# Encoder layer with rotary grouped-query attention, neighbourhood attention and gated projection

A Trainium2 kernel in Tile, and a series of changes to it. Each change is traced through the code, then its result is given.

The kernel normalises eight row tiles of x, splits each into high and low fp16 parts, transposes them by DMA into hT, and forms every projection as three fp16 products per chunk summed in PSUM. Thirteen input weight groups and four output groups pass through the two-slot pools wraw and whl, loaded two groups and prepared one group ahead of their use. The first interleave runs 64 units of grouped-query attention with the next projections as side work; the second runs 64 units of neighbourhood attention beside the gate projections, with the PV products a few steps behind the scores. Mixed outputs collect in mixA and mixB and are then split, transposed, projected, added to x and normalised. Semaphores are generated from the recorded accesses of each tile, and a tile whose tag has no free slot waits for an earlier tile's last reader.

## The reference

~~~python
import jax, jax.numpy as jnp
from jax import lax
import numpy as np
D_MODEL = 1024
BATCH = 1
SEQ = 1024
DEPTH = 1
GRID_W = 64
HEAD_DIM = 64
D_MIX = D_MODEL
A_HEADS = 8
A_KV_HEADS = 2
B_HEADS = 8
A_WIDTH = A_HEADS * HEAD_DIM
A_KV_WIDTH = A_KV_HEADS * HEAD_DIM
B_WIDTH = B_HEADS * HEAD_DIM
SPLITS = (A_WIDTH, A_KV_WIDTH, A_KV_WIDTH, A_WIDTH, B_WIDTH, B_WIDTH, B_WIDTH, B_WIDTH)
D_IN = sum(SPLITS)
Q_BLOCK = 128
AXIS_DIM = HEAD_DIM // 2
ROPE_PAIRS = AXIS_DIM // 2
ROPE_THETA = 10000.0
NA_KH = 8
NA_KW = 16
NA_COL_BLOCK = 16
NA_BAND = NA_COL_BLOCK + NA_KW
EPS = 1e-6
kernel_name = "hymba_gqa_axialrope_natten_encoder"
def _rmsnorm(x, gain):
    x32 = x.astype(jnp.float32)
    y = x32 * lax.rsqrt(jnp.mean(x32 * x32, axis=-1, keepdims=True) + EPS)
    return (y * gain.astype(jnp.float32)).astype(x.dtype)
def _axial_rope_tables(seq, dtype):
    t = jnp.arange(seq, dtype=jnp.int32)
    row = (t // GRID_W).astype(jnp.float32)
    col = (t % GRID_W).astype(jnp.float32)
    inv = ROPE_THETA ** (-jnp.arange(ROPE_PAIRS, dtype=jnp.float32) * (2.0 / AXIS_DIM))
    ang_r = row[:, None] * inv[None, :]
    ang_c = col[:, None] * inv[None, :]
    ang = jnp.concatenate([ang_r, ang_r, ang_c, ang_c], axis=-1)
    return jnp.cos(ang)[:, None, :].astype(dtype), jnp.sin(ang)[:, None, :].astype(dtype)
def _rotate_half_axial(x):
    shp = x.shape
    xr = x.reshape(shp[:-1] + (2, 2, ROPE_PAIRS))
    x1 = xr[..., 0, :]
    x2 = xr[..., 1, :]
    return jnp.stack([-x2, x1], axis=-2).reshape(shp)
def _gqa_blocked(q, k, v):
    b, s, h, d = q.shape
    hk = k.shape[2]
    g = h // hk
    nb = s // Q_BLOCK
    qb = q.reshape(b, nb, Q_BLOCK, hk, g, d).transpose(1, 0, 2, 3, 4, 5)
    scale = d ** -0.5
    def block(qi):
        sc = jnp.einsum('bqkgd,bskd->bkgqs', qi, k).astype(jnp.float32) * scale
        p = jax.nn.softmax(sc, axis=-1).astype(v.dtype)
        return jnp.einsum('bkgqs,bskd->bqkgd', p, v)
    o = lax.map(block, qb)
    return o.transpose(1, 0, 2, 3, 4, 5).reshape(b, s, h * d)
def _neighbourhood_attn(q, k, v, rpb):
    b, s, h, d = q.shape
    rows = s // GRID_W
    kh = min(NA_KH, rows)
    n_cb = GRID_W // NA_COL_BLOCK
    qg = q.reshape(b, rows, GRID_W, h, d)
    kg = k.reshape(b, rows, GRID_W, h, d)
    vg = v.reshape(b, rows, GRID_W, h, d)
    c = np.arange(GRID_W)
    col_start = np.clip(c - NA_KW // 2, 0, GRID_W - NA_KW)
    band_start = np.clip(np.arange(n_cb) * NA_COL_BLOCK - NA_KW // 2, 0, GRID_W - NA_BAND)
    band_cols = band_start[:, None] + np.arange(NA_BAND)[None, :]
    qc = c.reshape(n_cb, NA_COL_BLOCK)
    qcs = col_start.reshape(n_cb, NA_COL_BLOCK)
    kc = band_cols[:, None, :]
    col_valid = (kc >= qcs[..., None]) & (kc < qcs[..., None] + NA_KW)
    col_idx = np.clip(kc - qc[..., None] + (NA_KW - 1), 0, 2 * NA_KW - 2)
    rpb_col = rpb[:, :, col_idx]
    mask = jnp.asarray(col_valid[:, :, None, :])
    scale = d ** -0.5
    def row_block(args):
        r, q_row = args
        r0 = jnp.clip(r - kh // 2, 0, rows - kh)
        k_rows = lax.dynamic_slice_in_dim(kg, r0, kh, axis=1)
        v_rows = lax.dynamic_slice_in_dim(vg, r0, kh, axis=1)
        k_band = jnp.take(k_rows, band_cols, axis=2)
        v_band = jnp.take(v_rows, band_cols, axis=2)
        qb = q_row.reshape(b, n_cb, NA_COL_BLOCK, h, d)
        sc = jnp.einsum('bjqhd,bkjchd->bhjqkc', qb, k_band).astype(jnp.float32) * scale
        row_idx = r0 + jnp.arange(kh) - r + (NA_KH - 1)
        bias = rpb_col[:, row_idx].transpose(0, 2, 3, 1, 4)
        sc = jnp.where(mask, sc + bias.astype(jnp.float32), -jnp.inf)
        p = jax.nn.softmax(sc, axis=(-2, -1)).astype(v.dtype)
        o = jnp.einsum('bhjqkc,bkjchd->bjqhd', p, v_band)
        return o.reshape(b, GRID_W, h * d)
    o = lax.map(row_block, (jnp.arange(rows), qg.transpose(1, 0, 2, 3, 4)))
    return o.transpose(1, 0, 2, 3).reshape(b, s, h * d)
def setup_inputs(seed: int = 0) -> dict:
    key = jax.random.key(seed)
    ks = jax.random.split(key, 9)
    x = jax.random.normal(ks[0], (BATCH, SEQ, D_MODEL), jnp.float32)
    norm_gain = 1.0 + 0.02 * jax.random.normal(ks[1], (DEPTH, D_MODEL), jnp.float32)
    w_in = jax.random.normal(ks[2], (DEPTH, D_MODEL, D_IN), jnp.float32) * D_MODEL ** -0.5
    q_norm_a = 1.0 + 0.02 * jax.random.normal(ks[3], (DEPTH, HEAD_DIM), jnp.float32)
    k_norm_a = 1.0 + 0.02 * jax.random.normal(ks[4], (DEPTH, HEAD_DIM), jnp.float32)
    na_rpb = 0.02 * jax.random.normal(ks[5], (DEPTH, B_HEADS, 2 * NA_KH - 1, 2 * NA_KW - 1), jnp.float32)
    w_out = jax.random.normal(ks[6], (DEPTH, D_MIX, D_MODEL), jnp.float32) * D_MIX ** -0.5
    final_norm_gain = 1.0 + 0.02 * jax.random.normal(ks[7], (D_MODEL,), jnp.float32)
    return {"x": x, "norm_gain": norm_gain, "w_in": w_in, "q_norm_a": q_norm_a,
            "k_norm_a": k_norm_a, "na_rpb": na_rpb, "w_out": w_out,
            "final_norm_gain": final_norm_gain}
def reference(x, norm_gain, w_in, q_norm_a, k_norm_a, na_rpb, w_out, final_norm_gain):
    b, s, _ = x.shape
    cos, sin = _axial_rope_tables(s, x.dtype)
    split_at = [int(v) for v in np.cumsum(SPLITS)[:-1]]
    for l in range(DEPTH):
        h = _rmsnorm(x, norm_gain[l])
        proj = h @ w_in[l]
        q_a, k_a, v_a, g_a, q_b, k_b, v_b, g_b = jnp.split(proj, split_at, axis=-1)
        q_a = _rmsnorm(q_a.reshape(b, s, A_HEADS, HEAD_DIM), q_norm_a[l])
        k_a = _rmsnorm(k_a.reshape(b, s, A_KV_HEADS, HEAD_DIM), k_norm_a[l])
        q_a = q_a * cos + _rotate_half_axial(q_a) * sin
        k_a = k_a * cos + _rotate_half_axial(k_a) * sin
        v_a = v_a.reshape(b, s, A_KV_HEADS, HEAD_DIM)
        o_a = _gqa_blocked(q_a, k_a, v_a) * jax.nn.silu(g_a)
        o_b = _neighbourhood_attn(q_b.reshape(b, s, B_HEADS, HEAD_DIM),
                                  k_b.reshape(b, s, B_HEADS, HEAD_DIM),
                                  v_b.reshape(b, s, B_HEADS, HEAD_DIM), na_rpb[l])
        o_b = o_b * jax.nn.silu(g_b)
        mixed = jnp.concatenate([o_a, o_b], axis=-1)
        x = x + mixed @ w_out[l]
    return _rmsnorm(x, final_norm_gain)
_drawn_inputs = setup_inputs
def setup_inputs(seed=0):
    import zlib
    import numpy as np
    out = dict(_drawn_inputs(seed))
    spreads = {}
    factors = {'norm_gain': 8.0,
     'q_norm_a': 8.0,
     'k_norm_a': 8.0,
     'na_rpb': 34.614,
     'final_norm_gain': 8.194}
    for name, (base, spread) in spreads.items():
        noise = np.random.default_rng([zlib.crc32(name.encode()), seed]).standard_normal(out[name].shape)
        drawn = base * np.exp(spread * noise) if base else spread * noise
        out[name] = __import__('jax').numpy.asarray(drawn.astype(out[name].dtype))
    for name, factor in factors.items():
        out[name] = (out[name] * factor).astype(out[name].dtype)
    return out
~~~

## The kernel

This version passes the check below.

~~~python
from contextlib import ExitStack
import numpy as np
import concourse.bass as bass
import concourse.tile as tile
from concourse import mybir
from concourse._compat import with_exitstack
F32 = mybir.dt.float32
F16 = mybir.dt.float16
BF16 = mybir.dt.bfloat16
AF = mybir.ActivationFunctionType
OP = mybir.AluOpType
AX = mybir.AxisListType
PSUM = bass.MemoryType.PSUM
DRAM = bass.MemoryType.DRAM
P = 128
KC = 8
NU = 8
GC = 256
NH = 8
D = 64
NEG = -1.0e38
EPS = 1e-6
LN_P = 14.0 * float(np.log(2.0))
KVA, QA, QB, KB, VB, GA, GB = 0, 1, 3, 5, 7, 11, 9
ROW0 = [min(max(r - 4, 0), 8) for r in range(16)]
@with_exitstack
def kernel_body(ctx: ExitStack, tc: tile.TileContext, x: bass.AP, w: bass.AP, wo: bass.AP,
                              gain_in: bass.AP, gain_out: bass.AP, qk_gain: bass.AP, rpb: bass.AP,
                              rope: bass.AP, colmask: bass.AP, headmask: bass.AP, out: bass.AP):
    nc = tc.nc
    act, dve, pool, pe, sp = nc.scalar, nc.vector, nc.gpsimd, nc.tensor, nc.sync
    const = ctx.enter_context(tc.tile_pool(name="const", bufs=1))
    big = ctx.enter_context(tc.tile_pool(name="big", bufs=1))
    wraw = ctx.enter_context(tc.tile_pool(name="wraw", bufs=2))
    whl = ctx.enter_context(tc.tile_pool(name="whl", bufs=2))
    mixp = ctx.enter_context(tc.tile_pool(name="mixp", bufs=1))
    f2 = ctx.enter_context(tc.tile_pool(name="f2", bufs=5))
    w4 = ctx.enter_context(tc.tile_pool(name="w4", bufs=8))
    st8 = ctx.enter_context(tc.tile_pool(name="st8", bufs=3))
    b6 = ctx.enter_context(tc.tile_pool(name="b6", bufs=2))
    stb = ctx.enter_context(tc.tile_pool(name="stb", bufs=1))
    tiny = ctx.enter_context(tc.tile_pool(name="tiny", bufs=4))
    ps_s = ctx.enter_context(tc.tile_pool(name="ps_s", bufs=2, space=PSUM))
    ps_v = ctx.enter_context(tc.tile_pool(name="ps_v", bufs=2, space=PSUM))
    ps_p = ctx.enter_context(tc.tile_pool(name="ps_p", bufs=2, space=PSUM))
    dram = ctx.enter_context(tc.tile_pool(name="dram", bufs=1, space=DRAM))
    def dap(t, off, ap):
        return bass.AP(tensor=t.tensor, offset=t.offset + off, ap=ap)
    def rows_of(t, u, width, off, n):
        R, j = divmod(u, 4)
        return dap(t, (R * 512 + j * 16) * width + off, [[64 * width, 8], [width, 16], [1, n]])
    ones = const.tile([P, P], F32, name="ones")
    pool.memset(ones, 1.0)
    expo = const.tile([P, 2 * NU], F32, name="expo")
    pool.memset(expo[:, :NU], -0.5)
    pool.memset(expo[:, NU:], 0.5)
    mh = expo[:, :NU]
    gain = const.tile([P, 1024], F32, tag="gain", name="gain_i")
    sp.dma_start(gain, dap(gain_in, 0, [[0, P], [1, 1024]]))
    qkg = const.tile([P, 4, D], F32, name="qkg")
    pool.dma_start(qkg, dap(qk_gain, 0, [[0, P], [D, 4], [1, D]]))
    hm = const.tile([P, 2], F32, name="hm")
    pool.dma_start(hm, headmask)
    raw = {}
    def load_w(g):
        t = wraw.tile([P, KC, GC], F32, tag="raw", name=f"raw{g}")
        src = w[g] if g < 13 else wo[g - 13]
        pool.dma_start(t, src)
        raw[g] = t
    load_w(0)
    load_w(1)
    sm = const.tile([P, 96], F32, name="sm")
    S_, RC, EC = 0, 17, 34
    GX, GXI, GQ, GK, SCA = 51, 52, 53, 54, 55
    SCB, NSB, FB, VF = 56, 58, 60, 62
    G2 = 70
    def col(i, n=1):
        return sm[:, i:i + n]
    dve.tensor_reduce(out=col(GXI), in_=gain, axis=AX.X, op=OP.max, apply_absolute_value=True)
    dve.tensor_scalar(col(GXI), col(GXI), 1e-30, 2.0 ** -10, op0=OP.max, op1=OP.mult)
    dve.reciprocal(col(GX), col(GXI))
    dve.tensor_scalar(gain, gain, col(GX), None, op0=OP.mult)
    for k, dst in ((0, GQ), (2, GK)):
        dve.tensor_reduce(out=col(dst), in_=qkg[:, k, :], axis=AX.X, op=OP.max, apply_absolute_value=True)
        dve.tensor_scalar(col(dst), col(dst), 1e-30, 2.0 ** -12, op0=OP.max, op1=OP.mult)
    dve.tensor_tensor(col(SCA), col(GQ), col(GK), op=OP.mult)
    dve.tensor_scalar(col(SCA), col(SCA), 0.125, None, op0=OP.mult)
    for dst in (GQ, GK):
        dve.reciprocal(col(dst), col(dst))
    for k in range(4):
        dve.tensor_scalar(qkg[:, k, :], qkg[:, k, :], col(GQ if k < 2 else GK), None, op0=OP.mult)
    tabs = stb.tile([P, 4, NU, D], F32, tag="klo", name="tabs")
    for k in range(4):
        pool.dma_start(tabs[:, k], rope[k % 2])
    for k in range(4):
        pool.tensor_tensor(tabs[:, k], tabs[:, k], qkg[:, k:k + 1, :].to_broadcast([P, NU, D]), op=OP.mult)
    hT = [big.tile([P, KC, 1024], F16, tag=f"hT{i}", name=f"hT{i}") for i in range(2)]
    def x_tile(u):
        xt = w4.tile([P, 1024], F32, tag="w", name=f"x{u}")
        sp.dma_start(xt, rows_of(x, u, 1024, 0, 1024))
        hl = w4.tile([P, 2, 1024], F16, tag="w", name=f"xhl{u}")
        t1 = tiny.tile([P, 2], F32, tag="t", name=f"xs{u}")
        act.activation(hl.rearrange("p a b -> p (a b)")[:, :1024].bitcast(BF16), xt, AF.Square, accum_out=t1[:, :1])
        dve.tensor_scalar(t1[:, :1], t1[:, :1], 1.0 / 1024, EPS, op0=OP.mult, op1=OP.add)
        pool.tensor_tensor(t1[:, 1:], t1[:, :1], mh[:, :1], op=OP.pow)
        dve.scalar_tensor_tensor(xt, xt, t1[:, 1:], gain, op0=OP.mult, op1=OP.mult)
        act.activation(hl[:, 0], xt, AF.Copy)
        dve.tensor_tensor(hl[:, 1], xt, hl[:, 0], op=OP.subtract)
        for i in range(2):
            sp.dma_start_transpose(hT[i][:, :, u * P:(u + 1) * P], hl[:, i])
    wp = {}
    def prep_w(g):
        r = raw[g].rearrange("p a b -> p (a b)")
        t = whl.tile([P, 2, KC, GC], F16, tag="whl", name=f"whl{g}")
        hi, lo = t[:, 0], t[:, 1]
        rr = raw[g]
        ss = tiny.tile([P, 1], F32, tag="t", name=f"wss{g}")
        act.activation(hi.bitcast(BF16), rr, AF.Square, accum_out=ss)
        pt = ps_p.tile([P, 512], F32, tag="pj", name=f"pss{g}")
        pe.matmul(pt[:, :1], ones, ss, start=True, stop=True)
        dve.tensor_scalar(ss, pt[:, :1], 2.0 ** -28, 1e-30, op0=OP.mult, op1=OP.add)
        pool.tensor_tensor(col(S_ + g), ss, mh[:, :1], op=OP.pow)
        act.activation(hi, rr, AF.Copy, scale=col(S_ + g))
        dve.scalar_tensor_tensor(lo, rr, col(S_ + g), hi, op0=OP.mult, op1=OP.subtract)
        dve.reciprocal(col(RC + g), col(S_ + g))
        if g < 13:
            dve.tensor_scalar(col(RC + g), col(RC + g), col(GXI), None, op0=OP.mult)
        wp[g] = (hi, lo)
    def fin_scales():
        for hh in range(2):
            t = col(SCB + hh)
            dve.tensor_tensor(t, col(RC + QB + hh), col(RC + KB + hh), op=OP.mult)
            dve.tensor_scalar(t, t, 2.0 ** 28 / 8, None, op0=OP.mult)
            dve.tensor_scalar(col(NSB + hh), t, -1.0, None, op0=OP.mult)
        dve.reciprocal(col(FB, 2), col(SCB, 2))
    def proj(g, u, dst):
        hi, lo = wp[g]
        n = 0
        for k in range(KC):
            for a, b in ((0, hi), (0, lo), (1, hi)):
                pe.matmul(dst, hT[a][:, k, u * P:(u + 1) * P], b[:, k], start=n == 0, stop=n == 23)
                n += 1
    def proj_pair(g, up):
        pt = ps_p.tile([P, 2, GC], F32, tag="pj", name=f"pj{g}_{up}")
        for i in range(2):
            proj(g, 2 * up + i, pt[:, i])
        return pt
    qTa = [st8.tile([P, 4, 1024], F16, tag="st8", name=f"qTa{i}") for i in range(2)]
    kTa = b6.tile([P, 3, 1024], F16, tag="b6", name="kTa")
    va = b6.tile([P, NU, 2, 2, D], F16, tag="b6", name="va")
    mixA = [mixp.tile([P, 512], F32, tag=f"mA{u}", name=f"mA{u}") for u in range(NU)]
    def split_q(stage, i, src_hi, q32, swap, nh):
        a, b = (D, 0) if swap else (0, D)
        return stage[:, i, :, a:a + D], stage[:, i, :, b:b + D]
    def norm_rope(g, up, src, nh, kq):
        n = 2 * nh
        s3 = src.rearrange("p a (h d) -> p a h d", d=D)
        sq = f2.tile([P, 2, nh, D], F32, tag="f2", name=f"sq{g}_{up}")
        act.activation(sq, s3, AF.Square)
        t = tiny.tile([P, 2, NU], F32, tag="t8", name=f"nt{g}_{up}")
        dve.tensor_reduce(out=t[:, 0, :n], in_=sq.rearrange("p a h d -> p (a h) d"), axis=AX.X, op=OP.add)
        dve.tensor_scalar(t[:, 0, :n], t[:, 0, :n], 1.0 / D, col(EC + g), op0=OP.mult, op1=OP.add)
        pool.tensor_tensor(t[:, 1, :n], t[:, 0, :n], mh[:, :n], op=OP.pow)
        qn = f2.tile([P, 2, nh, D], F32, tag="f2", name=f"qn{g}_{up}")
        rs = t[:, 1, :n].rearrange("p (a h) -> p a h", a=2)[:, :, :, None].to_broadcast([P, 2, nh, D])
        dve.tensor_tensor(qn, s3, rs, op=OP.mult)
        C = tabs[:, 2 * kq, 2 * up:2 * up + 2, None, :].to_broadcast([P, 2, nh, D])
        Sn = tabs[:, 2 * kq + 1, 2 * up:2 * up + 2, None, :].to_broadcast([P, 2, nh, D])
        t2 = f2.tile([P, 2, nh, D], F32, tag="f2", name=f"t2{g}_{up}")
        for a, b in ((0, 32), (32, 0)):
            pool.tensor_tensor(t2[:, :, :, a:a + 32], qn[:, :, :, b:b + 32], Sn[:, :, :, a:a + 32], op=OP.mult)
        pool.tensor_tensor(qn, qn, C, op=OP.mult)
        pool.tensor_tensor(qn, qn, t2, op=OP.add)
        return qn
    def eps_c2(g):
        t = col(EC + g)
        dve.reciprocal(t, col(RC + g))
        dve.tensor_tensor(t, t, t, op=OP.mult)
        dve.tensor_scalar(t, t, EPS, None, op0=OP.mult)
    def do_qa(hh, up):
        g = QA + hh
        pt = proj_pair(g, up)
        q = norm_rope(g, up, pt, 4, 0)
        stg = f2.tile([P, 2, 4, P], F16, tag="f2", name=f"qs{g}_{up}")
        a, b = (0, D) if hh == 0 else (D, 0)
        act.activation(stg[:, :, :, a:a + D], q, AF.Copy)
        dve.tensor_tensor(stg[:, :, :, b:b + D], q, stg[:, :, :, a:a + D], op=OP.subtract)
        for i in range(2):
            u = 2 * up + i
            sp.dma_start_transpose(qTa[hh][:, :, u * P:(u + 1) * P], stg[:, i].rearrange("p a b -> p (a b)"))
    def do_kva(up):
        pt = proj_pair(KVA, up)
        k = norm_rope(KVA, up, pt[:, :, :P], 2, 1)
        stg = f2.tile([P, 2, 3, P], F16, tag="f2", name=f"ks_{up}")
        act.activation(stg[:, :, :2, :D], k, AF.Copy)
        act.activation(stg[:, :, :2, D:], k, AF.Copy)
        dve.tensor_tensor(stg[:, :, 2, :].rearrange("p a (h d) -> p a h d", d=D), k, stg[:, :, :2, :D], op=OP.subtract)
        for i in range(2):
            u = 2 * up + i
            sp.dma_start_transpose(kTa[:, :, u * P:(u + 1) * P], stg[:, i].rearrange("p a b -> p (a b)"))
        vs = pt[:, :, P:].rearrange("p a (h d) -> p a h d", d=D)
        act.activation(va[:, 2 * up:2 * up + 2, :, 0, :], vs, AF.Copy, scale=2.0 ** -14)
        for i in range(2):
            dve.scalar_tensor_tensor(va[:, 2 * up + i, :, 1, :], vs[:, i], 2.0 ** -14, va[:, 2 * up + i, :, 0, :],
                                     op0=OP.mult, op1=OP.subtract)
    qTb = [stb.tile([P, 4, 1024], F16, tag=f"qTb{i}", name=f"qTb{i}") for i in range(2)]
    khh = stb.tile([P, NH, 1024], F16, tag="khh", name="khh")
    klo = None
    def do_qb(hh, up):
        pt = proj_pair(QB + hh, up)
        stg = f2.tile([P, 2, 2, 2, 2, D], F16, tag="f2", name=f"qbs{hh}_{up}")
        p4 = pt.rearrange("p a (h e d) -> p a h e d", e=2, d=D)
        for e in range(2):
            act.activation(stg[:, :, :, e, e, :], p4[:, :, :, e, :], AF.Copy, scale=2.0 ** -14)
            for i in range(2):
                dve.scalar_tensor_tensor(stg[:, i, :, e, 1 - e, :], p4[:, i, :, e, :], 2.0 ** -14,
                                         stg[:, i, :, e, e, :], op0=OP.mult, op1=OP.subtract)
        for i in range(2):
            u = 2 * up + i
            sp.dma_start_transpose(qTb[hh][:, :, u * P:(u + 1) * P], stg[:, i].rearrange("p a b c d -> p (a b c d)"))
    khs = {}
    def do_kb(hh, pr, R):
        hi, lo = wp[KB + hh]
        pt = ps_p.tile([P, 512], F32, tag="pj", name=f"kb{hh}_{pr}_{R}")
        n = 0
        for k in range(KC):
            for a, b in ((0, hi), (1, hi), (0, lo)):
                mv = hT[a][:, k, R * 512:(R + 1) * 512].rearrange("p (j r c) -> p r j c", j=4, r=8)
                pe.matmul(pt, b[:, k, pr * P:(pr + 1) * P], mv, start=n == 0, stop=n == 23)
                n += 1
        if R == 0:
            khs[0] = f2.tile([P, 1024], F16, tag="f2", name=f"kh{hh}_{pr}")
        cs = slice(R * 512, (R + 1) * 512)
        kh = khs[0][:, cs]
        act.activation(kh, pt, AF.Copy, scale=2.0 ** -14)
        pp = 2 * hh + pr
        dve.scalar_tensor_tensor(klo[:, pp, cs], pt, 2.0 ** -14, kh, op0=OP.mult, op1=OP.subtract)
        if R == 1:
            for e in range(2):
                for half in range(2):
                    pool.dma_start(khh[half * D:(half + 1) * D, 2 * pp + e], khs[0][e * D:(e + 1) * D])
    vscr = dram.tile([1024, 2, 512], F16, name="vscr")
    def do_vb(hh, up):
        pt = proj_pair(VB + hh, up)
        stg = f2.tile([P, 2, 4, 2, D], F16, tag="f2", name=f"vs{hh}_{up}")
        p4 = pt.rearrange("p a (h d) -> p a h d", d=D)
        act.activation(stg[:, :, :, 0, :], p4, AF.Copy, scale=2.0 ** -14)
        for i in range(2):
            dve.scalar_tensor_tensor(stg[:, i, :, 1, :], p4[:, i], 2.0 ** -14, stg[:, i, :, 0, :],
                                     op0=OP.mult, op1=OP.subtract)
            pool.dma_start(rows_of(vscr, 2 * up + i, 1024, hh * 512, 512), stg[:, i].rearrange("p a b c -> p (a b c)"))
    mixB = None
    def do_gb(hh, up):
        pt = proj_pair(GB + hh, up)
        th = f2.tile([P, 2, GC], F32, tag="f2", name=f"thb{hh}_{up}")
        act.activation(th, pt, AF.Tanh, scale=col(G2 + 2 + hh))
        for i in range(2):
            dve.scalar_tensor_tensor(mixB[up][:, i, hh * GC:(hh + 1) * GC], th[:, i], 1.0, pt[:, i],
                                     op0=OP.add, op1=OP.mult)
    def do_ga(hh, up):
        pt = proj_pair(GA + hh, up)
        th = f2.tile([P, 2, GC], F32, tag="f2", name=f"tha{hh}_{up}")
        act.activation(th, pt, AF.Tanh, scale=col(G2 + hh))
        dve.scalar_tensor_tensor(th, th, 1.0, pt, op0=OP.add, op1=OP.mult)
        for i in range(2):
            m = mixA[2 * up + i][:, hh * GC:(hh + 1) * GC]
            dve.scalar_tensor_tensor(m, th[:, i], col(G2 + hh), m, op0=OP.mult, op1=OP.mult)
    pv = {}
    sums = {}
    pts = {}
    def a_qk(hh, u, h):
        s = ps_s.tile([P, 1024], F32, tag="s", name=f"s{hh}_{u}_{h}")
        q = qTa[hh][:, h, u * P:(u + 1) * P]
        for c in range(2):
            cs = slice(c * 512, (c + 1) * 512)
            pe.matmul(s[:, cs], q, kTa[:, hh, cs], start=True, stop=False)
        r0 = hh * D
        for c in range(2):
            cs = slice(c * 512, (c + 1) * 512)
            pe.matmul(s[:, cs], q[r0:r0 + D], kTa[r0:r0 + D, 2, cs], start=False, stop=True)
        if h == 0:
            sums[hh, u] = tiny.tile([P, 4], F32, tag="sum", name=f"sum{hh}_{u}")
        nm = tiny.tile([P, 1], F32, tag="t", name=f"nm{hh}_{u}_{h}")
        dve.tensor_reduce(out=nm, in_=s, axis=AX.X, op=OP.max, negate=True)
        dve.tensor_scalar(nm, nm, col(SCA), LN_P, op0=OP.mult, op1=OP.add)
        hl = w4.tile([P, 2, 1024], F16, tag="w", name=f"p{hh}_{u}_{h}")
        p32 = w4.tile([P, 1024], F32, tag="w", name=f"p32{hh}_{u}_{h}")
        act.activation(hl[:, 0], s, AF.Exp, bias=nm, scale=col(SCA))
        act.activation(p32, s, AF.Exp, bias=nm, scale=col(SCA), accum_out=sums[hh, u][:, h:h + 1])
        dve.tensor_tensor(hl[:, 1], p32, hl[:, 0], op=OP.subtract)
        pt = w4.tile([P, 16, P], F16, tag="w", name=f"pt{hh}_{u}_{h}")
        sp.dma_start_transpose(pt, hl.rearrange("p a b -> p (a b)"))
        pts[hh, u, h] = pt
    def a_pv(hh, u, h):
        if h == 0:
            pv[hh, u] = ps_v.tile([P, NH, D], F32, tag="pv", name=f"pv{hh}_{u}")
        o = pv[hh, u][:, h]
        pt = pts.pop((hh, u, h))
        n = 0
        for kt in range(8):
            for a, b in ((0, 0), (0, 1), (8, 0)):
                pe.matmul(o, pt[:, a + kt], va[:, kt, hh, b, :], start=n == 0, stop=n == 23)
                n += 1
        if h == 3:
            sm4 = sums[hh, u]
            dve.reciprocal(sm4, sm4)
            dve.tensor_scalar(sm4, sm4, col(RC + KVA), 2.0 ** 14, op0=OP.mult, op1=OP.mult)
            dve.tensor_tensor(mixA[u][:, hh * GC:(hh + 1) * GC].rearrange("p (h d) -> p h d", d=D), pv[hh, u][:, :4],
                              sm4[:, :, None].to_broadcast([P, 4, D]), op=OP.mult)
    braw = dram.tile([P, 1440], F32, name="braw")
    bscr = dram.tile([P, 1440], F32, name="bscr")
    def gather_bias():
        for c in range(16):
            sp.dma_start(dap(braw, c * 8 * 1440, [[1440, 8], [32, 45], [1, 32]]),
                         dap(rpb, 15 - c, [[45 * 48, 8], [48, 45], [1, 32]]))
    def build_bias():
        t = tiny.tile([P, 1], F32, tag="t", name="fb")
        dve.tensor_scalar(t, hm[:, :1], col(FB), None, op0=OP.mult)
        dve.scalar_tensor_tensor(t, hm[:, 1:], col(FB + 1), t, op0=OP.mult, op1=OP.add)
        for i in range(2):
            cs = slice(i * 720, (i + 1) * 720)
            b = w4.tile([P, 720], F32, tag="w", name=f"bu{i}")
            m = w4.tile([P, 720], F32, tag="w", name=f"bm{i}")
            pool.dma_start(b, braw[:, cs])
            pool.dma_start(m, colmask[:, cs])
            dve.scalar_tensor_tensor(b, b, t, m, op0=OP.mult, op1=OP.add)
            pool.dma_start(bscr[:, cs], b)
    bias = {}
    def new_bias(R):
        for i in range(2):
            bias[R, i] = b6.tile([P, 4, 384], F32, tag="b6", name=f"bias{R}_{i}")
            pool.memset(bias[R, i], NEG)
    def load_bias(R, ty, hh):
        b = bias[R, hh]
        tt = {0: 2, 1: 1, 2: 0}[ty]
        for r in range(8):
            ra = 8 * R + r
            d0 = ROW0[ra] - ra + 7
            o0 = (ROW0[ra] - 4 * R) * 32
            pool.dma_start(b[r * 16:(r + 1) * 16, :, o0:o0 + 256],
                           dap(bscr, hh * 4 * 1440 + tt * 480 + d0 * 32, [[8 * 1440, 16], [1440, 4], [1, 256]]))
    vt = {}
    def load_v(R, j):
        t = st8.tile([P, 3, NH, 2, D], F16, tag="st8", name=f"v{R}_{j}")
        bs = min(max(16 * j - 8, 0), 32)
        for c in range(3):
            pool.dma_start(t[:, c].rearrange("p a b c -> p (a b c)"),
                           dap(vscr, ((4 * R + 4 * c) * 64 + bs) * 1024, [[64 * 1024, 4], [1024, 32], [1, 1024]]))
        vt[R, j] = t
    def b_qk(R, j, h):
        u = 4 * R + j
        hh, h4i = divmod(h, 4)
        bs = min(max(16 * j - 8, 0), 32)
        s = ps_s.tile([P, 384], F32, tag="s", name=f"sb{u}_{h}")
        q = qTb[hh][:, h4i, u * P:(u + 1) * P]
        r0 = (h % 2) * D
        def win(a):
            return a.rearrange("p (r c) -> p r c", c=64)[:, 4 * R:4 * R + 12, bs:bs + 32]
        pe.matmul(s, q, win(khh[:, h]), start=True, stop=False)
        pe.matmul(s, q[r0:r0 + D], win(klo[r0:r0 + D, h // 2]), start=False, stop=True)
        if h == 0:
            sums["b", u] = tiny.tile([P, NH], F32, tag="sumb", name=f"sumb{u}")
        th = w4.tile([P, 2, 384], F32, tag="w", name=f"t{u}_{h}")
        t = th[:, 0]
        hl = th[:, 1].bitcast(F16).rearrange("p (a b) -> p a b", a=2)
        mx = tiny.tile([P, 1], F32, tag="t", name=f"mx{u}_{h}")
        dve.tensor_tensor_reduce(out=t, in0=s, in1=bias[R, hh][:, h4i], scale=1.0, scalar=-3e38,
                                 op0=OP.add, op1=OP.max, accum_out=mx)
        dve.tensor_scalar(mx, mx, col(NSB + hh), LN_P, op0=OP.mult, op1=OP.add)
        act.activation(hl[:, 0], t, AF.Exp, bias=mx, scale=col(SCB + hh))
        act.activation(t, t, AF.Exp, bias=mx, scale=col(SCB + hh), accum_out=sums["b", u][:, h:h + 1])
        dve.tensor_tensor(hl[:, 1], t, hl[:, 0], op=OP.subtract)
        pt = f2.tile([P, 6, P], F16, tag="f2", name=f"ptb{u}_{h}")
        sp.dma_start_transpose(pt, hl.rearrange("p a b -> p (a b)"))
        pts["b", u, h] = pt
    def b_pv(R, j, h):
        u = 4 * R + j
        if h == 0:
            pv["b", u] = ps_v.tile([P, NH, D], F32, tag="pv", name=f"pvb{u}")
        o = pv["b", u][:, h]
        pt = pts.pop(("b", u, h))
        n = 0
        for c in range(3):
            for a, b in ((0, 0), (0, 1), (3, 0)):
                pe.matmul(o, pt[:, a + c], vt[R, j][:, c, h, b, :], start=n == 0, stop=n == 8)
                n += 1
        if h == NH - 1:
            s8 = sums["b", u]
            dve.reciprocal(s8, s8)
            dve.tensor_tensor(s8, s8, col(VF, NH), op=OP.mult)
            ot = f2.tile([P, NH, D], F32, tag="f2", name=f"ob{u}")
            dve.tensor_tensor(ot, pv["b", u], s8[:, :, None].to_broadcast([P, NH, D]), op=OP.mult)
            m = mixB[u // 2][:, u % 2].rearrange("p (h d) -> p h d", d=D)
            dve.tensor_tensor(m, m, ot, op=OP.mult)
    mT, x2, rws = {}, {}, {}
    def out_split(u):
        t = tiny.tile([P, 4], F32, tag="t4", name=f"os{u}", bufs=8)
        hl = w4.tile([P, 2, 1024], F16, tag="w", name=f"mhl{u}")
        src = (mixA[u], mixB[u // 2][:, u % 2])
        for i, m in enumerate(src):
            act.activation(hl[:, 0, i * 512:(i + 1) * 512].bitcast(BF16), m, AF.Square, accum_out=t[:, i:i + 1])
        dve.tensor_tensor(t[:, 0:1], t[:, 0:1], t[:, 1:2], op=OP.add)
        dve.tensor_scalar(t[:, 0:1], t[:, 0:1], 2.0 ** -30, 1e-36, op0=OP.mult, op1=OP.add)
        pool.tensor_tensor(t[:, 2:3], t[:, 0:1], mh[:, :1], op=OP.pow)
        dve.reciprocal(t[:, 3:4], t[:, 2:3])
        for i, m in enumerate(src):
            c = slice(i * 512, (i + 1) * 512)
            act.activation(hl[:, 0, c], m, AF.Copy, scale=t[:, 2:3])
            dve.scalar_tensor_tensor(hl[:, 1, c], m, t[:, 2:3], hl[:, 0, c], op0=OP.mult, op1=OP.subtract)
        sp.dma_start_transpose(mT[u], hl.rearrange("p a b -> p (a b)"))
        rws[u] = t[:, 3:4]
    def out_alloc():
        a = stb.tile([P, 4, 16, P], F16, tag="khh", name="mT0")
        b = big.tile([P, 4, 16, P], F16, tag="hT0", name="mT1")
        c = big.tile([P, 4, 1024], F32, tag="hT1", name="x20")
        d = [stb.tile([P, 2, 1024], F32, tag=f"qTb{i}", name=f"x2{i + 1}") for i in range(2)]
        for u in range(NU):
            mT[u] = (a, b)[u // 4][:, u % 4]
            x2[u] = c[:, u] if u < 4 else d[(u - 4) // 2][:, u % 2]
    def load_x2(u):
        sp.dma_start(x2[u], rows_of(x, u, 1024, 0, 1024))
    def out_proj(g, up):
        pt = ps_p.tile([P, 2, GC], F32, tag="pj", name=f"po{g}_{up}")
        hi, lo = wp[g]
        for i in range(2):
            n = 0
            for k in range(KC):
                for a, b in ((0, hi), (0, lo), (8, hi)):
                    pe.matmul(pt[:, i], mT[2 * up + i][:, a + k], b[:, k], start=n == 0, stop=n == 23)
                    n += 1
        cs = slice((g - 13) * GC, (g - 12) * GC)
        for i in range(2):
            u = 2 * up + i
            rw = tiny.tile([P, 1], F32, tag="t", name=f"rw{g}_{u}")
            dve.tensor_tensor(rw, rws[u], col(RC + g), op=OP.mult)
            dve.scalar_tensor_tensor(x2[u][:, cs], pt[:, i], rw, x2[u][:, cs], op0=OP.mult, op1=OP.add)
    def final(u):
        t = tiny.tile([P, 2], F32, tag="t", name=f"of{u}")
        y = w4.tile([P, 1024], F32, tag="w", name=f"y{u}")
        act.activation(y, x2[u], AF.Square, accum_out=t[:, :1])
        dve.tensor_scalar(t[:, :1], t[:, :1], 1.0 / 1024, EPS, op0=OP.mult, op1=OP.add)
        pool.tensor_tensor(t[:, 1:], t[:, :1], mh[:, :1], op=OP.pow)
        dve.scalar_tensor_tensor(y, x2[u], t[:, 1:], gout, op0=OP.mult, op1=OP.mult)
        sp.dma_start(rows_of(out, u, 1024, 0, 1024), y)
    def L(f, *a):
        return lambda: f(*a)
    def half(dst, g):
        dve.tensor_scalar(col(dst), col(RC + g), 0.5, None, op0=OP.mult)
    def vfac():
        for hh in range(2):
            t = tiny.tile([P, 1], F32, tag="t", name=f"vf{hh}")
            dve.tensor_tensor(t, col(RC + VB + hh), col(G2 + 2 + hh), op=OP.mult)
            dve.tensor_scalar(col(VF + 4 * hh, 4), t.to_broadcast([P, 4]), 2.0 ** 14, None, op0=OP.mult)
    def grp(g, steps, pre=(), post=()):
        w = list(pre) + [steps[0], L(prep_w, g + 1)] if g < 16 else list(pre) + [steps[0]]
        if g + 2 < 17:
            w.append(L(load_w, g + 2))
        return w + list(steps[1:]) + list(post)
    def interleave(units, work, skew, qk, pvf, marks=()):
        n = len(units) + skew
        marks = [(0, 0), *marks, (n, len(work))]
        w = 0
        for i in range(n):
            if i < len(units):
                qk(*units[i])
            (i0, w0), (i1, w1) = next((p, q) for p, q in zip(marks, marks[1:]) if p[0] <= i < q[0])
            while w < w0 + (w1 - w0) * (i + 1 - i0) // (i1 - i0):
                work[w]()
                w += 1
            if i >= skew:
                pvf(*units[i - skew])
    def start_klo():
        nonlocal klo
        klo = stb.tile([P, 4, 1024], F16, tag="klo", name="klo_t")
    UP = range(4)
    for u in range(NU):
        x_tile(u)
        if u == 0:
            prep_w(0)
        if u == 2:
            prep_w(1)
    load_w(2)
    eps_c2(KVA)
    for up in UP:
        do_kva(up)
    gather_bias()
    eps_c2(QA)
    for f in grp(1, [L(do_qa, 0, up) for up in UP]):
        f()
    work = grp(2, [L(do_qa, 1, up) for up in UP], [L(eps_c2, QA + 1)], [start_klo])
    work += grp(3, [L(do_qb, 0, up) for up in UP])
    work += grp(4, [L(do_qb, 1, up) for up in UP])
    kbs = [(pr, R) for pr in range(2) for R in range(2)]
    work += grp(5, [L(do_kb, 0, pr, R) for pr, R in kbs])
    work += grp(6, [L(do_kb, 1, pr, R) for pr, R in kbs], (), [fin_scales, build_bias])
    work += grp(7, [L(do_vb, 0, up) for up in UP])
    work += grp(8, [L(do_vb, 1, up) for up in UP], (), [L(load_v, 0, 0)])
    interleave([(hh, u, h) for hh in range(2) for u in range(NU) for h in range(4)], work, 2, a_qk, a_pv)
    mixB = [w4.tile([P, 2, 512], F32, tag="w", name=f"mB{u}") for u in range(4)]
    gout = const.tile([P, 1024], F32, tag="gain", name="gain_o")
    sp.dma_start(gout, dap(gain_out, 0, [[0, P], [1, 1024]]))
    work = grp(9, [L(do_gb, 0, up) for up in UP], [L(half, G2 + 2, 9)])
    head = len(work) + 3
    work += grp(10, [L(do_gb, 1, up) for up in UP], [L(half, G2 + 3, 10), vfac])
    work += grp(11, [L(do_ga, 0, up) for up in UP], [L(half, G2, 11)])
    work += grp(12, [L(do_ga, 1, up) for up in UP], [L(half, G2 + 1, 12)])
    tail = 4
    late = work[-tail:]
    work = work[:-tail]
    units = []
    for R in range(2):
        for ty, js in ((0, (0,)), (1, (1, 2)), (2, (3,))):
            for h in range(NH):
                for j in js:
                    units.append((R, j, h))
    def b_unit(R, j, h):
        if j in (0, 1, 3) and h % 4 == 0:
            if j == 0 and h == 0:
                new_bias(R)
                for i in range(R == 0, 3):
                    load_v(R, i)
            load_bias(R, {0: 0, 1: 1, 3: 2}[j], h // 4)
        b_qk(R, j, h)
    def b_done(R, j, h):
        b_pv(R, j, h)
        if (j, h) == (0, NH - 1):
            load_v(R, 3)
    interleave(units, work, 3, b_unit, b_done, [(10, head)])
    out_alloc()
    for u in range(NU):
        load_x2(u)
    for i, f in enumerate(late):
        f()
        if i:
            out_split(2 * i - 2)
            out_split(2 * i - 1)
    out_split(6)
    out_split(7)
    for g in range(13, 17):
        for f in grp(g, [L(out_proj, g, up) for up in UP]):
            f()
    for u in range(NU):
        final(u)
def _columns():
    half = np.arange(32)
    perm = np.array([a * 32 + h * 16 + i for h in range(2) for a in range(2) for i in range(16)])
    qa = np.concatenate([h * 64 + perm for h in range(8)])
    ka = 512 + np.concatenate([h * 64 + perm for h in range(2)])
    va = np.arange(640, 768)
    seg = lambda a: np.arange(a, a + 512)
    cols = np.concatenate([ka, va, qa, seg(1280), seg(1792), seg(2304), seg(2816), seg(768)])
    return cols, perm
def _shape_tables():
    t = np.arange(1024)
    inv = (10000.0 ** (-np.arange(16, dtype=np.float32) * np.float32(2.0 / 32))).astype(np.float32)
    ang = np.concatenate([(t // 64).astype(np.float32)[:, None] * inv, (t % 64).astype(np.float32)[:, None] * inv], 1)
    c, s = np.cos(ang).astype(np.float32), np.sin(ang).astype(np.float32)
    cos = np.concatenate([c, c], 1)
    sin = np.concatenate([-s, s], 1)
    order = t.reshape(2, 8, 4, 16).transpose(0, 2, 1, 3).reshape(8, 128)
    rope = np.stack([a[order].transpose(1, 0, 2) for a in (cos, sin)])
    cm = np.zeros((16, 8, 3, 15, 32), np.float32)
    for ty, j in ((0, 3), (1, 1), (2, 0)):
        bs = min(max(16 * j - 8, 0), 32)
        for c in range(16):
            cc = 16 * j + c
            st = min(max(cc - 8, 0), 48)
            kc = bs + np.arange(32)
            cm[c, :, ty] = np.where((kc >= st) & (kc < st + 16), 0.0, NEG)[None, None, :]
    hm = np.zeros((16, 8, 2), np.float32)
    hm[:, :4, 0] = 1.0
    hm[:, 4:, 1] = 1.0
    return np.ascontiguousarray(rope, dtype=np.float32), cm.reshape(128, 1440), hm.reshape(128, 2)
def _layout(x, norm_gain, w_in, q_norm_a, k_norm_a, na_rpb, w_out, final_norm_gain):
    cols, perm = _columns()
    rope, cm, hm = _shape_tables()
    swap = np.concatenate([perm[32:], perm[:32]])
    w = np.asarray(w_in)[0][:, cols].reshape(8, 128, 13, 256).transpose(2, 1, 0, 3)
    wo = np.asarray(w_out)[0].reshape(8, 128, 4, 256).transpose(2, 1, 0, 3)
    q, k = np.asarray(q_norm_a)[0], np.asarray(k_norm_a)[0]
    wide = np.pad(np.asarray(na_rpb)[0], ((0, 0), (0, 0), (16, 16)))
    rpb = np.stack([wide[:, :, o:o + 47] for o in (0, 8, 16)], axis=1)
    rpb = np.pad(rpb, ((0, 0), (0, 0), (0, 0), (0, 1)))
    return {
        "x": np.asarray(x)[0], "w": w, "wo": wo, "gain_in": np.asarray(norm_gain)[0],
        "gain_out": np.asarray(final_norm_gain), "qk_gain": np.stack([q[perm], q[swap], k[perm], k[swap]]),
        "rpb": rpb, "rope": rope, "colmask": cm, "headmask": hm,
    }
_INS = ["x", "w", "wo", "gain_in", "gain_out", "qk_gain", "rpb", "rope", "colmask", "headmask"]
_OUTS = [((1, 1024, 1024), "float32")]
def kernel(**inputs):
    import concourse.bacc as _bacc
    import concourse.tile as _tile
    from concourse import mybir as _mybir
    from concourse.bass_utils import run_bass_kernel_spmd as _run
    laid = _layout(**inputs)
    nc = _bacc.Bacc("TRN2", target_bir_lowering=False, num_devices=1)
    arrays, args = {}, []
    for name in _INS:
        a = np.ascontiguousarray(laid[name])
        arrays[f"in_{name}_dram"] = a
        args.append(nc.dram_tensor(f"in_{name}_dram", a.shape, _mybir.dt.from_np(a.dtype), kind="ExternalInput").ap())
    for i, (shape, dtype) in enumerate(_OUTS):
        dt = _mybir.dt.from_np(np.dtype(dtype))
        args.append(nc.dram_tensor(f"out_{i}_dram", shape, dt, kind="ExternalOutput").ap())
    args[-1] = args[-1][0]
    with _tile.TileContext(nc) as tc:
        kernel_body(tc, *args)
    r = _run(nc, [arrays], core_ids=[0])
    return r.results[0]["out_0_dram"]
~~~

## The check

Each version is built for the chip and then run in the instruction-level simulator with its race detector on. The run must end, and the outputs must be finite and agree with the reference within bounds. A version can fail by a data race (a PSUM bank conflict among them), a semaphore race, a deadlock, NaN or inf, wrong values, a read of memory that it has not written, or a refusal by the build. The simulator fills memory that was never written with NaN and refuses most reads of bytes that still belong to an earlier tile. Tile gives a tile its slot at its first write; tiles of one tag take their slots in the order in which the code first writes them, while other ready work may be reordered; a deadlock over slots is found when the kernel is built.

## Change 1, to the kernel above

~~~diff
--- before.py
+++ after.py
@@ -456,19 +456,21 @@
         if g + 2 < 17:
             w.append(L(load_w, g + 2))
         return w + list(steps[1:]) + list(post)
-    def interleave(units, work, skew, qk, pvf, marks=()):
-        n = len(units) + skew
-        marks = [(0, 0), *marks, (n, len(work))]
+    def interleave(units, work, skew, qk, pvf, head=0):
+        n = len(units)
         w = 0
-        for i in range(n):
-            if i < len(units):
+        while w < head:
+            work[w]()
+            w += 1
+        left = len(work) - w
+        for i in range(n + skew):
+            if i < n:
                 qk(*units[i])
-            (i0, w0), (i1, w1) = next((p, q) for p, q in zip(marks, marks[1:]) if p[0] <= i < q[0])
-            while w < w0 + (w1 - w0) * (i + 1 - i0) // (i1 - i0):
+            if i >= skew:
+                pvf(*units[i - skew])
+            while w - head < left * (i + 1) // (n + skew):
                 work[w]()
                 w += 1
-            if i >= skew:
-                pvf(*units[i - skew])
     def start_klo():
         nonlocal klo
         klo = stb.tile([P, 4, 1024], F16, tag="klo", name="klo_t")
@@ -525,7 +527,7 @@
         b_pv(R, j, h)
         if (j, h) == (0, NH - 1):
             load_v(R, 3)
-    interleave(units, work, 3, b_unit, b_done, [(10, head)])
+    interleave(units, work, 3, b_unit, b_done, head)
     out_alloc()
     for u in range(NU):
         load_x2(u)
~~~

The change gives interleave a head count: the first head entries of work run before any unit, the rest are spread over the units, and pvf now precedes the work of its step. Two things are to be checked: whether both halves of mixB and col(VF, NH) are written before each b_pv that reads them, and whether the eight "w" slots suffice once mixB holds four before the first b_qk.

`grp(9, ...)` yields seven entries, so `head` is 10, and entries 7 to 9 are `half`, `vfac` and `do_gb(1, 0)`. All ten are issued before unit 0, so `col(VF, NH)` and both halves of `mixB[0]` are written before any `b_pv`. `work` holds 25 entries, and the other 15 are spread over 67 steps. `do_gb(1, 1)`, `do_gb(1, 2)` and `do_gb(1, 3)` are entries 12, 13 and 14 and run at steps 13, 17 and 22. The first multiplies into `mixB[1]`, `mixB[2]` and `mixB[3]` come with u = 2, 4 and 6, at steps 26, 42 and 58. Every write precedes its read.

The four `mixB` tiles leave four "w" slots. Each `b_qk` takes one, `th`, whose last reader is the transpose into `pt`, and `pt` lies in `f2`. With a skew of 3 at most four `pt` are live, and the fifth `f2` slot serves `ot` and the gate tiles, which wait for no later unit. So no `th` is held for a later unit or for a later "w" tile, and four slots rotate freely.

The first interleave keeps its counts, 47 entries over 66 steps: `do_qa(1, 3)`, entry 6, runs at step 9, before unit 32 reads `qTa[1]`.

Verdict: it passes the check.

Result: the version passed the check.

## Change 2, to the kernel above

~~~diff
--- before.py
+++ after.py
@@ -33,13 +33,13 @@
     big = ctx.enter_context(tc.tile_pool(name="big", bufs=1))
     wraw = ctx.enter_context(tc.tile_pool(name="wraw", bufs=2))
     whl = ctx.enter_context(tc.tile_pool(name="whl", bufs=2))
-    mixp = ctx.enter_context(tc.tile_pool(name="mixp", bufs=1))
+    mixp = ctx.enter_context(tc.tile_pool(name="mixp", bufs=4))
     f2 = ctx.enter_context(tc.tile_pool(name="f2", bufs=5))
     w4 = ctx.enter_context(tc.tile_pool(name="w4", bufs=8))
     st8 = ctx.enter_context(tc.tile_pool(name="st8", bufs=3))
     b6 = ctx.enter_context(tc.tile_pool(name="b6", bufs=2))
     stb = ctx.enter_context(tc.tile_pool(name="stb", bufs=1))
-    tiny = ctx.enter_context(tc.tile_pool(name="tiny", bufs=4))
+    tiny = ctx.enter_context(tc.tile_pool(name="tiny", bufs=16))
     ps_s = ctx.enter_context(tc.tile_pool(name="ps_s", bufs=2, space=PSUM))
     ps_v = ctx.enter_context(tc.tile_pool(name="ps_v", bufs=2, space=PSUM))
     ps_p = ctx.enter_context(tc.tile_pool(name="ps_p", bufs=2, space=PSUM))
@@ -56,11 +56,12 @@
     pool.memset(expo[:, NU:], 0.5)
     mh = expo[:, :NU]
     gain = const.tile([P, 1024], F32, tag="gain", name="gain_i")
-    sp.dma_start(gain, dap(gain_in, 0, [[0, P], [1, 1024]]))
-    qkg = const.tile([P, 4, D], F32, name="qkg")
-    pool.dma_start(qkg, dap(qk_gain, 0, [[0, P], [D, 4], [1, D]]))
-    hm = const.tile([P, 2], F32, name="hm")
-    pool.dma_start(hm, headmask)
+    xts = []
+    for u in range(NU):
+        xts.append(w4.tile([P, 1024], F32, tag="w", name=f"x{u}"))
+        sp.dma_start(xts[u], rows_of(x, u, 1024, 0, 1024))
+        if u == 0:
+            act.dma_start(gain, dap(gain_in, 0, [[0, P], [1, 1024]]))
     raw = {}
     def load_w(g):
         t = wraw.tile([P, KC, GC], F32, tag="raw", name=f"raw{g}")
@@ -69,6 +70,10 @@
         raw[g] = t
     load_w(0)
     load_w(1)
+    qkg = const.tile([P, 4, D], F32, name="qkg")
+    pool.dma_start(qkg, dap(qk_gain, 0, [[0, P], [D, 4], [1, D]]))
+    hm = const.tile([P, 2], F32, name="hm")
+    pool.dma_start(hm, headmask)
     sm = const.tile([P, 96], F32, name="sm")
     S_, RC, EC = 0, 17, 34
     GX, GXI, GQ, GK, SCA = 51, 52, 53, 54, 55
@@ -96,9 +101,8 @@
         pool.tensor_tensor(tabs[:, k], tabs[:, k], qkg[:, k:k + 1, :].to_broadcast([P, NU, D]), op=OP.mult)
     hT = [big.tile([P, KC, 1024], F16, tag=f"hT{i}", name=f"hT{i}") for i in range(2)]
     def x_tile(u):
-        xt = w4.tile([P, 1024], F32, tag="w", name=f"x{u}")
-        sp.dma_start(xt, rows_of(x, u, 1024, 0, 1024))
-        hl = w4.tile([P, 2, 1024], F16, tag="w", name=f"xhl{u}")
+        xt = xts[u]
+        hl = mixp.tile([P, 2, 1024], F16, tag="m", name=f"xhl{u}")
         t1 = tiny.tile([P, 2], F32, tag="t", name=f"xs{u}")
         act.activation(hl.rearrange("p a b -> p (a b)")[:, :1024].bitcast(BF16), xt, AF.Square, accum_out=t1[:, :1])
         dve.tensor_scalar(t1[:, :1], t1[:, :1], 1.0 / 1024, EPS, op0=OP.mult, op1=OP.add)
@@ -136,8 +140,13 @@
     def proj(g, u, dst):
         hi, lo = wp[g]
         n = 0
-        for k in range(KC):
-            for a, b in ((0, hi), (0, lo), (1, hi)):
+        trips = ((0, hi), (0, lo), (1, hi))
+        if g == KVA and u < 2:
+            seq = [(k, a, b) for a, b in ((0, hi), (1, hi), (0, lo)) for k in range(KC)]
+        else:
+            seq = [(k, a, b) for k in range(KC) for a, b in trips]
+        for k, a, b in seq:
+            if True:
                 pe.matmul(dst, hT[a][:, k, u * P:(u + 1) * P], b[:, k], start=n == 0, stop=n == 23)
                 n += 1
     def proj_pair(g, up):
@@ -148,7 +157,6 @@
     qTa = [st8.tile([P, 4, 1024], F16, tag="st8", name=f"qTa{i}") for i in range(2)]
     kTa = b6.tile([P, 3, 1024], F16, tag="b6", name="kTa")
     va = b6.tile([P, NU, 2, 2, D], F16, tag="b6", name="va")
-    mixA = [mixp.tile([P, 512], F32, tag=f"mA{u}", name=f"mA{u}") for u in range(NU)]
     def split_q(stage, i, src_hi, q32, swap, nh):
         a, b = (D, 0) if swap else (0, D)
         return stage[:, i, :, a:a + D], stage[:, i, :, b:b + D]
@@ -263,7 +271,7 @@
         act.activation(th, pt, AF.Tanh, scale=col(G2 + hh))
         dve.scalar_tensor_tensor(th, th, 1.0, pt, op0=OP.add, op1=OP.mult)
         for i in range(2):
-            m = mixA[2 * up + i][:, hh * GC:(hh + 1) * GC]
+            m = mixA[up][:, i, hh * GC:(hh + 1) * GC]
             dve.scalar_tensor_tensor(m, th[:, i], col(G2 + hh), m, op0=OP.mult, op1=OP.mult)
     pv = {}
     sums = {}
@@ -305,7 +313,7 @@
             sm4 = sums[hh, u]
             dve.reciprocal(sm4, sm4)
             dve.tensor_scalar(sm4, sm4, col(RC + KVA), 2.0 ** 14, op0=OP.mult, op1=OP.mult)
-            dve.tensor_tensor(mixA[u][:, hh * GC:(hh + 1) * GC].rearrange("p (h d) -> p h d", d=D), pv[hh, u][:, :4],
+            dve.tensor_tensor(mixA[u // 2][:, u % 2, hh * GC:(hh + 1) * GC].rearrange("p (h d) -> p h d", d=D), pv[hh, u][:, :4],
                               sm4[:, :, None].to_broadcast([P, 4, D]), op=OP.mult)
     braw = dram.tile([P, 1440], F32, name="braw")
     bscr = dram.tile([P, 1440], F32, name="bscr")
@@ -394,9 +402,9 @@
             dve.tensor_tensor(m, m, ot, op=OP.mult)
     mT, x2, rws = {}, {}, {}
     def out_split(u):
-        t = tiny.tile([P, 4], F32, tag="t4", name=f"os{u}", bufs=8)
+        t = tiny.tile([P, 4], F32, tag="t4", name=f"os{u}")
         hl = w4.tile([P, 2, 1024], F16, tag="w", name=f"mhl{u}")
-        src = (mixA[u], mixB[u // 2][:, u % 2])
+        src = (mixA[u // 2][:, u % 2], mixB[u // 2][:, u % 2])
         for i, m in enumerate(src):
             act.activation(hl[:, 0, i * 512:(i + 1) * 512].bitcast(BF16), m, AF.Square, accum_out=t[:, i:i + 1])
         dve.tensor_tensor(t[:, 0:1], t[:, 0:1], t[:, 1:2], op=OP.add)
@@ -469,6 +477,7 @@
                 w += 1
             if i >= skew:
                 pvf(*units[i - skew])
+    mixA = [mixp.tile([P, 2, 512], F32, tag="m", name=f"mA{u}") for u in range(4)]
     def start_klo():
         nonlocal klo
         klo = stb.tile([P, 4, 1024], F16, tag="klo", name="klo_t")
~~~

The change loads all eight x tiles up front, moves xhl and a paired mixA into four shared mixp slots, enlarges tiny, and reorders the first KVA products and some early loads. Two things are to be checked: whether every xhl tile is released before a mixA tile needs its "m" slot, and whether the pools, with tiny at sixteen buffers, still fit a partition of SBUF.

The `mixA` list is requested above the `x_tile` calls, but a slot is given at the first write. Tag "m" is therefore written as `xhl0` to `xhl7`, then `mA0` to `mA3`. Each `xhl` is last read by its two `sp.dma_start_transpose` calls, which need no later "m" tile, so eight pass through four slots. `mA0` is first written in `a_pv` at h == 3, whose scores need `kTa` and hence all of `hT`. By then all four slots can come free for exactly four `mixA` tiles, and no "m" tile follows. `a_pv`, `do_ga` and `out_split` all address tile u // 2, half u % 2.

Per partition, "m" takes 4 × 4 KiB = 16 KiB, the same as eight 2 KiB tiles did. `tiny` has five tags, 32 + 64 + 32 + 32 + 32 bytes, times 16, which is 3 KiB. With `const` at 6 and the rest at 182 KiB, the total is 207, under the roughly 208 KiB that the Trainium skill's "SBUF — State Buffer" gives. The sixteen "t4" slots cover the eight live `rws`.

The eight x tiles fill the eight "w" slots exactly, and the reordered products still number 24 with one start and one stop.

Verdict: it passes the check.

Result: the version passed the check.

## Change 3, to the kernel above

~~~diff
--- before.py
+++ after.py
@@ -33,7 +33,7 @@
     big = ctx.enter_context(tc.tile_pool(name="big", bufs=1))
     wraw = ctx.enter_context(tc.tile_pool(name="wraw", bufs=2))
     whl = ctx.enter_context(tc.tile_pool(name="whl", bufs=2))
-    mixp = ctx.enter_context(tc.tile_pool(name="mixp", bufs=1))
+    mixp = ctx.enter_context(tc.tile_pool(name="mixp", bufs=4))
     f2 = ctx.enter_context(tc.tile_pool(name="f2", bufs=5))
     w4 = ctx.enter_context(tc.tile_pool(name="w4", bufs=8))
     st8 = ctx.enter_context(tc.tile_pool(name="st8", bufs=3))
~~~

The change raises bufs of the pool mixp from 1 to 4 and leaves the eight mixA tiles, each with its own tag, as they were. Two things are to be checked: whether a_pv, do_ga and out_split still reach the same mixA[u] tile, and whether four slots for each of the tags mA0 to mA7 fit in SBUF beside the other pools.

`mixA` is a Python list built once, with one `mixp.tile` call per u and a tag of its own for each. `a_pv` writes `mixA[u]`, `do_ga` scales `mixA[2 * up + i]` and `out_split` reads `mixA[u]`, all through that list. No second tile of any tag is requested, so the added slots change no addressing and no order.

Each tile is [128, 512] in F32, 2 KiB per partition. Eight tags with four slots each take 64 KiB, where one slot each took 16. The pools in order take about 6 KiB for `const`, 32 for `big`, 16 for `wraw`, 16 for `whl`, 64 for `mixp`, 10 for `f2`, 32 for `w4` and 24 for `st8`, together about 200 KiB.

The Trainium skill's page "SBUF — State Buffer" leaves about 208 KiB usable per partition, so about 8 remain. `b6` holds two slots sized by `kTa` and the bias tiles, 3 × 1024 × 2 bytes = 6 KiB each, and needs 12. It cannot be placed, and `stb` with a further 40 KiB still stands behind it.

Verdict: the build refuses it.

Result: the version was refused by the build.

~~~text
ValueError: Not enough space for pool "b6" with 12 kb per partition, max_allocated=0 in MemoryType.SB. There was 7.875 kb per partition left
  Pool allocated at kernel.py:40
  line 608, in kernel: kernel_body(tc, *args)
~~~

## Change 4, on top of change 2

~~~diff
--- before.py
+++ after.py
@@ -33,7 +33,7 @@
     big = ctx.enter_context(tc.tile_pool(name="big", bufs=1))
     wraw = ctx.enter_context(tc.tile_pool(name="wraw", bufs=2))
     whl = ctx.enter_context(tc.tile_pool(name="whl", bufs=2))
-    mixp = ctx.enter_context(tc.tile_pool(name="mixp", bufs=4))
+    mixp = ctx.enter_context(tc.tile_pool(name="mixp", bufs=1))
     f2 = ctx.enter_context(tc.tile_pool(name="f2", bufs=5))
     w4 = ctx.enter_context(tc.tile_pool(name="w4", bufs=8))
     st8 = ctx.enter_context(tc.tile_pool(name="st8", bufs=3))
@@ -345,7 +345,7 @@
             ra = 8 * R + r
             d0 = ROW0[ra] - ra + 7
             o0 = (ROW0[ra] - 4 * R) * 32
-            pool.dma_start(b[r * 16:(r + 1) * 16, :, o0:o0 + 256],
+            (sp, pool)[r % 2].dma_start(b[r * 16:(r + 1) * 16, :, o0:o0 + 256],
                            dap(bscr, hh * 4 * 1440 + tt * 480 + d0 * 32, [[8 * 1440, 16], [1440, 4], [1, 256]]))
     vt = {}
     def load_v(R, j):
~~~

The change lowers bufs of mixp from 4 to 1 and issues the row loads of load_bias alternately from sp and pool. Two things are to be checked: whether the sp loads into bias are ordered after the pool memset and the writes of bscr, and whether the xhl and mixA tiles of tag "m" can each obtain a slot while earlier ones are still to be read.

`load_bias` writes `bias[R, hh]` after the pool memset and reads `bscr` after `build_bias` has stored it. Both are recorded tile accesses, and the waits follow from them on any queue; `gather_bias` already writes `braw` from sp while `build_bias` reads it through pool. The sp loads are ordered.

Tag "m" now has one slot. Each `xhl` leaves it after its two transposes, so all eight pass. `mA0` then takes it in `a_pv(0, 0, 3)`. `mA1` is first written in `a_pv(0, 2, 3)`, while `mA0` must live until `out_split(1)`. Before that, `do_ga(1, 0)` needs columns 256 to 511 of both rows of `mA0`, which `a_pv(1, 0, 3)` and `a_pv(1, 1, 3)` write.

`pv[0, 2]` and `pv[0, 3]` both wait to be copied into `mA1` and hold the two "pv" slots, so `a_pv(0, 4, 0)` cannot start. Seven `pt` tiles, from (0, 4, 0) to (0, 5, 2), stay in "w"; `hl` of (0, 5, 3) takes the eighth slot and its `p32` has none. No later unit gets "w" tiles, so `a_pv(1, 0, 3)` never runs and `mA0` is never released. The circle is closed.

Verdict: it deadlocks.

Result: the version deadlocked.

~~~text
DeadlockException: Deadlock detected!
Tile x20_7261 (needed by I-7264, InstDMACopy from kernel.py::429) is waiting for a slot of tag 'hT1' of pool 'big' (bufs=1); all of that tag's slots are held by hT1_157.
Tile bias0_0_4974 (needed by I-4975, InstMemset from kernel.py::340) is waiting for a slot of tag 'b6' of pool 'b6' (bufs=2); all of that tag's slots are held by kTa_160, va_161.
Tile mA1_169 (needed by I-1719, InstTensorTensor from kernel.py::316) is waiting for a slot of tag 'm' of pool 'mixp' (bufs=1); all of that tag's slots are held by mA0_168.
Tile x21_7262 (needed by I-7268, InstDMACopy from kernel.py::429) is waiting for a slot of tag 'qTb0' of pool 'stb' (bufs=1); all of that tag's slots are held by qTb0_162.
[cut]
~~~

## Change 5, on top of change 2

~~~diff
--- before.py
+++ after.py
@@ -140,13 +140,8 @@
     def proj(g, u, dst):
         hi, lo = wp[g]
         n = 0
-        trips = ((0, hi), (0, lo), (1, hi))
-        if g == KVA and u < 2:
-            seq = [(k, a, b) for a, b in ((0, hi), (1, hi), (0, lo)) for k in range(KC)]
-        else:
-            seq = [(k, a, b) for k in range(KC) for a, b in trips]
-        for k, a, b in seq:
-            if True:
+        for k in range(KC):
+            for a, b in ((0, hi), (0, lo), (1, hi)):
                 pe.matmul(dst, hT[a][:, k, u * P:(u + 1) * P], b[:, k], start=n == 0, stop=n == 23)
                 n += 1
     def proj_pair(g, up):
@@ -345,7 +340,7 @@
             ra = 8 * R + r
             d0 = ROW0[ra] - ra + 7
             o0 = (ROW0[ra] - 4 * R) * 32
-            pool.dma_start(b[r * 16:(r + 1) * 16, :, o0:o0 + 256],
+            (sp, pool)[r % 2].dma_start(b[r * 16:(r + 1) * 16, :, o0:o0 + 256],
                            dap(bscr, hh * 4 * 1440 + tt * 480 + d0 * 32, [[8 * 1440, 16], [1440, 4], [1, 256]]))
     vt = {}
     def load_v(R, j):
~~~

The change restores the single k-major product order in proj for every group and issues the row loads of load_bias alternately from sp and pool. Two things are to be checked: whether proj still accumulates its 24 products with start on the first and stop on the last, and whether the sp loads follow the memset of bias and the writes of bscr without blocking the sp transposes they depend on.

`proj` loops over eight k and three pairs, 24 products, with `start=n == 0` and `stop=n == 23`. The order it replaces for `KVA` had the same 24 products. The two halves of `pt` share one bank, and `proj` issues all 24 of one half before the next `start`, so clearing the bank's bits breaks no open sum.

The even r of `load_bias` now go through sp and the odd r through pool, onto disjoint groups of 16 partitions. The Trainium skill's "DMA: Bandwidth & Descriptors" says that a shared queue does not order dependent DMAs, so the order after the memset and after the `bscr` stores rests on semaphores from recorded accesses, whichever queue issues.

For R = 0 the memsets wait for `kTa` and `va`, whose last readers are the final `a_qk` and `a_pv`. The transposes feeding those stand earlier in the code. For R = 1 they wait for score reads of the R = 0 units, whose "w" slots are freed by earlier transposes. Later reloads wait for earlier writes of the same tiles and for earlier `tensor_tensor_reduce` reads. No sp load waits for a later sp transpose, so the queue advances.

Verdict: it passes the check.

Result: the version passed the check.
